# A change to a kernel

A Trainium2 kernel in Tile. Each change is traced through the code before it is run; then its result is given, and at the end why.

## The inputs

From the reference program:

~~~python
D_MODEL = 1024
BATCH = 1
SEQ = 1024
DEPTH = 1
D_MIX = D_MODEL
W_A = D_MIX // 2
HA_HEAD_DIM = 128
HA_HEADS = W_A // HA_HEAD_DIM
W_B = D_MIX - W_A
HB_HEAD_DIM = 64
HB_HEADS = W_B // HB_HEAD_DIM
HGRN_CHUNK = 64
DECAY_LORA = max(32, int(round(1.8 * W_B ** 0.5 / 32)) * 32)
AAA_LORA = max(32, int(round(1.8 * W_B ** 0.5 / 32)) * 32)
GATE_LORA = max(32, int(round(0.6 * W_B ** 0.8 / 32)) * 32)
N_HGRN_COLS = 4 * W_A
N_RWKV_COLS = 3 * W_B + DECAY_LORA + AAA_LORA + GATE_LORA
D_IN_PROJ = N_HGRN_COLS + N_RWKV_COLS
D_FF = ((8 * D_MODEL // 3 + 255) // 256) * 256
NORM_EPS = 1e-6
RWKV_GN_EPS = 64e-5
L2_EPS = 1e-12
kernel_name = 'hybrid_hgrn2_rwkv7_macaron'
_first_inputs = setup_inputs
~~~

The reference program's inputs, by name, type and shape:

~~~text
x: float32 [1, 1024, 1024]
ffn1_norm: float32 [1, 1024]
ffn1_w_gate: float32 [1, 1024, 2816]
ffn1_w_up: float32 [1, 1024, 2816]
ffn1_w_down: float32 [1, 2816, 1024]
mix_norm: float32 [1, 1024]
w_in: float32 [1, 1024, 3744]
hgrn_lb_logits: float32 [2, 512]
hgrn_out_norm: float32 [1, 512]
rwkv_shift_mu: float32 [1, 1696]
rwkv_w0: float32 [1, 512]
rwkv_w2: float32 [1, 32, 512]
rwkv_a0: float32 [1, 512]
rwkv_a2: float32 [1, 32, 512]
rwkv_g2: float32 [1, 96, 512]
rwkv_k_k: float32 [1, 512]
rwkv_k_a: float32 [1, 512]
rwkv_r_k: float32 [1, 8, 64]
rwkv_gn_w: float32 [1, 512]
rwkv_gn_b: float32 [1, 512]
w_out: float32 [1, 1024, 1024]
ffn2_norm: float32 [1, 1024]
ffn2_w_gate: float32 [1, 1024, 2816]
ffn2_w_up: float32 [1, 1024, 2816]
ffn2_w_down: float32 [1, 2816, 1024]
final_norm: float32 [1024]
~~~

## The kernel

This version passes the check below.

~~~python
import math
from contextlib import ExitStack
from types import SimpleNamespace
import concourse.bass as bass
import concourse.tile as tile
from concourse import mybir
from concourse._compat import with_exitstack
F32 = mybir.dt.float32
F32R = mybir.dt.float32r
U8 = mybir.dt.uint8
AF = mybir.ActivationFunctionType
ALU = mybir.AluOpType
P = 128
D = 1024
KD = 8
T = 1024
TB = 512
NB = T // TB
NF = 22
GROUPS = ((0, 4), (4, 4), (8, 4), (12, 4), (16, 3), (19, 3))
EPS = 1e-6
GN_EPS = 64e-5
C = 64
H = C // 2
NC = TB // C
CW = math.exp(-0.5)
NLOW = 64
NG = 96
AHEAD = 6000
RMS_AT = 4
SOON = 20000
COLS = {}
_n = 0
for _name, _w in (("n1", 8), ("nm", 8), ("n2", 8), ("nf", 8), ("lg", 8), ("onorm", 4), ("mu", 14),
                  ("w0", 4), ("a0", 4), ("k_k", 4), ("k_a", 4), ("r_k", 4), ("gn_w", 4), ("gn_b", 4)):
    COLS[_name] = (_n, _n + _w)
    _n += _w
NCOL = _n
def f32(ap):
    return ap.bitcast(F32)
class Half:
    def __init__(self, hi, lo):
        self.hi, self.lo = hi, lo
    def __getitem__(self, idx):
        return Half(self.hi[idx], self.lo[idx])
def split(E, raw, hi, lo):
    nc = E.nc
    nc.scalar.copy(out=hi, in_=raw)
    nc.vector.tensor_tensor(out=lo, in0=raw, in1=f32(hi), op=ALU.subtract)
    return Half(hi, lo)
def load_w(E, src, n):
    out = []
    with E.tc.high_priority(AHEAD):
        for i in range(0, n, 4):
            m = min(4, n - i) * P
            raw = E.wraw.tile([P, 512], F32, name="w_raw")
            E.nc.sync.dma_start(out=raw[:, :m], in_=src[:, i * P:i * P + m])
            hi = E.whl.tile([P, 512], F32R, name="w_hi")
            lo = E.whl.tile([P, 512], F32R, name="w_lo")
            w = split(E, raw[:, :m], hi[:, :m], lo[:, :m])
            out += [w[:, c:c + P] for c in range(0, m, P)]
    return out
def mm3(E, ps, pairs, at=None, hook=None):
    n = len(pairs)
    for i, (w, x) in enumerate(pairs):
        if i == at:
            hook()
        E.nc.tensor.matmul(ps, w.hi, x.hi, start=(i == 0), stop=False)
        E.nc.tensor.matmul(ps, w.hi, x.lo, start=False, stop=False)
        E.nc.tensor.matmul(ps, w.lo, x.hi, start=False, stop=(i == n - 1))
def psum(E):
    name = E.idle.pop(0) if E.idle else "psf"
    return getattr(E, name).tile([P, TB], F32, name=name)
def mix_rows(E, out, w, x, tile):
    hi, lo = tile(F32R), tile(F32R)
    s = split(E, x, hi, lo)
    E.nc.tensor.matmul(out, w, s.lo, start=True, stop=False)
    E.nc.tensor.matmul(out, w, s.hi, start=False, stop=True)
def rsqrt(E, out, in_, n, eps):
    E.nc.scalar.activation(out=out, in_=in_, func=AF.Sqrt, scale=1.0 / n, bias=eps)
    E.nc.vector.reciprocal(out=out, in_=out)
def rsqrt_act(E, out, in_, n, eps):
    E.nc.scalar.activation(out=out, in_=in_, func=AF.Ln, scale=1.0 / n, bias=eps)
    E.nc.scalar.activation(out=out, in_=out, func=AF.Exp, scale=-0.5)
def square_sum(E, xs):
    nc = E.nc
    with E.tc.high_priority(AHEAD):
        acc = None
        for k in range(KD):
            s = E.ft.tile([P, TB], F32, name="ft")
            nc.scalar.activation(out=s, in_=xs[k], func=AF.Square)
            if acc is not None:
                nc.vector.tensor_tensor(out=s, in0=acc, in1=s, op=ALU.add)
            acc = s
        hi, lo = (E.ft.tile([P, TB], F32R, name="ft") for _ in range(2))
        return split(E, acc, hi, lo)
def rstd_of(E, xs):
    nc = E.nc
    s = square_sum(E, xs)
    ps = E.psf.tile([P, TB], F32, name="psf")
    nc.tensor.matmul(ps, E.ones_r, s.lo, start=True, stop=False)
    nc.tensor.matmul(ps, E.ones_r, s.hi, start=False, stop=True)
    r = E.rs.tile([P, TB], F32, name="rs")
    with E.tc.high_priority(AHEAD):
        rsqrt(E, r, ps, D, E.eps)
    return r
def gain_split(E, xs, g, r=None):
    nc = E.nc
    out = []
    with E.tc.high_priority(AHEAD):
        for k in range(KD):
            hi = E.hp.tile([P, TB], F32R, name="h_hi")
            lo = E.hp.tile([P, TB], F32R, name="h_lo")
            if r is not None:
                h = E.ft.tile([P, TB], F32, name="ft")
                nc.vector.scalar_tensor_tensor(out=h, in0=xs[k], scalar=g[:, k:k + 1], in1=r, op0=ALU.mult, op1=ALU.mult)
                out.append(split(E, h, hi, lo))
                continue
            nc.scalar.activation(out=hi, in_=xs[k], func=AF.Copy, scale=g[:, k:k + 1])
            nc.vector.scalar_tensor_tensor(out=lo, in0=xs[k], scalar=g[:, k:k + 1], in1=f32(hi), op0=ALU.mult, op1=ALU.subtract)
            out.append(Half(hi, lo))
    return out
def ffn(E, xs, g, wgu, wdn, r=None, finish=None):
    nc = E.nc
    normed = r is not None
    h = gain_split(E, xs, g, r)
    wait = bool(E.idle)
    def rms():
        nonlocal r
        r = rstd_of(E, xs)
    def product(f, j, *at):
        w = load_w(E, wgu[f, :, j, :], KD)
        p = psum(E)
        mm3(E, p, list(zip(w, h)), *at)
        return p
    def gate(pg, pu, half):
        with E.tc.high_priority(AHEAD):
            s = E.ft.tile([P, TB], F32, name="ft")
            if normed:
                nc.scalar.activation(out=s, in_=pg, func=AF.Silu)
            else:
                nc.vector.tensor_tensor(out=s, in0=pg, in1=r, op=ALU.mult)
                nc.scalar.activation(out=s, in_=s, func=AF.Silu)
                nc.vector.tensor_tensor(out=s, in0=s, in1=r, op=ALU.mult)
            if half:
                nc.vector.scalar_tensor_tensor(out=s, in0=pu, scalar=0.5, in1=s, op0=ALU.mult, op1=ALU.mult)
            else:
                nc.vector.tensor_tensor(out=s, in0=pu, in1=s, op=ALU.mult)
            hi = E.ap.tile([P, TB], F32R, name="a_hi")
            lo = E.ap.tile([P, TB], F32R, name="a_lo")
            return split(E, s, hi, lo)
    late = []
    for f0, nf in GROUPS:
        a = []
        last = finish and f0 + nf == NF
        if last:
            w_last = finish.weights(E, wdn, f0, nf)
        for f in range(f0, f0 + nf):
            if wait and f == 1:
                late.append(product(f, 0, RMS_AT, rms))
            else:
                late += [product(f, j) for j in range(len(late) % 2, 2)]
            if wait and f == 0:
                continue
            if r is None:
                rms()
            a.append(gate(*late[:2], last))
            if wait and f == 1:
                late.append(product(f, 1))
                a.append(gate(*late[2:], last))
            late = []
        if last:
            finish(E, xs, a, w_last)
            return
        if f0 + nf < NF:
            late.append(product(f0 + nf, 0))
        for d in range(KD):
            w = load_w(E, wdn[d, :, f0 * P:(f0 + nf) * P], nf)
            p = E.psf.tile([P, TB], F32, name="psf")
            mm3(E, p, list(zip(w, a)))
            with E.tc.high_priority(AHEAD):
                nc.vector.scalar_tensor_tensor(out=xs[d], in0=p, scalar=0.5, in1=xs[d], op0=ALU.mult, op1=ALU.add)
class Finish:
    def __init__(self, nf_row, out):
        self.nf_row, self.out = nf_row, out
    def weights(self, E, wdn, f0, nf):
        nc = E.nc
        self.gain = []
        for h in range(2):
            t = E.ev.tile([P, TB + 1], F32, name="ev")[:, 0:TB]
            nc.sync.dma_start(out=t, in_=self.nf_row[:, h * TB:(h + 1) * TB].broadcast_to([P, TB]))
            self.gain.append(t)
        w = []
        with E.tc.high_priority(AHEAD):
            for h in range(2):
                for f in range(f0, f0 + nf):
                    raw = E.wraw.tile([P, 512], F32, name="w_raw")
                    nc.sync.dma_start(out=raw.rearrange("p (d c) -> p d c", c=P), in_=wdn[4 * h:4 * h + 4, :, f * P:(f + 1) * P].rearrange("d p c -> p d c"))
                    w.append(split(E, raw, E.sh.tile([P, TB], F32R, name="sh"), E.sr.tile([P, TB + 1], F32R, name="sr")[:, 0:TB]))
        return [w[:nf], w[nf:]]
    def __call__(self, E, xs, a, w):
        nc = E.nc
        E.idle = ["hq", "hq", "rq", "rq", "ry"]
        for t in range(TB // P):
            tok = slice(t * P, (t + 1) * P)
            ss = E.rw.tile([P, 2], F32, name="ff")
            y = []
            for h in range(2):
                p = psum(E)
                for d in range(4):
                    nc.tensor.matmul(p[:, d * P:(d + 1) * P], xs[4 * h + d][:, tok], E.ident, start=(d == 0), stop=False, is_transpose=True)
                for i, (x, m) in enumerate(zip(a, w[h])):
                    nc.tensor.matmul(p, x.hi[:, tok], m.hi, start=False, stop=False)
                    nc.tensor.matmul(p, x.lo[:, tok], m.hi, start=False, stop=False)
                    nc.tensor.matmul(p, x.hi[:, tok], m.lo, start=False, stop=(i == len(a) - 1))
                sq = E.rs.tile([P, TB], F32, name="rs")
                nc.scalar.activation(out=sq, in_=p, func=AF.Square, accum_out=ss[:, h:h + 1])
                o = E.ft.tile([P, TB], F32, name="ft")
                nc.vector.tensor_tensor(out=o, in0=p, in1=self.gain[h], op=ALU.mult)
                y.append(o)
            r = E.rw.tile([P, 1], F32, name="gf")
            nc.vector.tensor_tensor(out=r, in0=ss[:, 0:1], in1=ss[:, 1:2], op=ALU.add)
            rsqrt(E, r, r, D, E.eps)
            nc.scalar.activation(out=y[0], in_=y[0], func=AF.Copy, scale=r)
            nc.vector.tensor_scalar(out=y[1], in0=y[1], scalar1=r, scalar2=None, op0=ALU.mult)
            for h, q in enumerate((nc.scalar, nc.sync)):
                q.dma_start(out=self.out[tok, h * TB:(h + 1) * TB], in_=y[h])
def stack3(E, dst, raw, o, moving):
    nc = E.nc
    hi, lo, x = dst[o:o + 32], dst[32 - o:64 - o], dst[64:96]
    nc.scalar.copy(out=hi, in_=raw)
    if moving:
        nc.vector.tensor_tensor(out=lo, in0=raw, in1=f32(hi), op=ALU.subtract)
        nc.scalar.copy(out=x, in_=raw)
    else:
        nc.scalar.copy(out=lo, in_=raw)
        nc.vector.tensor_tensor(out=x, in0=raw, in1=f32(hi), op=ALU.subtract)
def project_in(E, b, xs, g, win, wlow, midway):
    nc = E.nc
    tc = E.tc
    h = gain_split(E, xs, g)
    def rms():
        nonlocal r
        r = rstd_of(E, xs)
    def proj(src, *at):
        w = load_w(E, src, KD)
        p = psum(E)
        mm3(E, p, list(zip(w, h)), *at)
        return p
    r = None
    low = [E.rw.tile([96, TB], F32R, name=f"low{i}") for i in range(2)]
    lraw = E.ev.tile([P, TB + 1], F32, name="ev")[0:NLOW, 0:TB]
    sgl = E.sr.tile([P, TB + 1], F32, name="sr")[0:NG, 0:TB]
    sg = [E.rw.tile([NG, TB], F32R, name=n) for n in ("sgh", "sgl")]
    ps = [proj(wlow[0]), proj(wlow[1]), proj(win[0], RMS_AT, rms)]
    for i, (dst, m) in enumerate(((lraw, NLOW), (sgl, NG))):
        p = ps[i]
        with tc.high_priority(AHEAD):
            e = E.ev.tile([P, TB + 1], F32, name="ev")
            nc.vector.tensor_tensor(out=e[0:m, 1:], in0=p[0:m], in1=r[0:m], op=ALU.mult)
            nc.gpsimd.tensor_copy(out=e[0:m, 0:1], in_=E.carry[0:m, b, 12 + i:13 + i])
            if b + 1 < NB:
                nc.gpsimd.tensor_copy(out=E.carry[0:m, b + 1, 12 + i:13 + i], in_=e[0:m, TB:TB + 1])
            shift(E, dst, e[0:m], 12 + i)
    with tc.high_priority(AHEAD):
        nc.scalar.activation(out=lraw[0:32], in_=lraw[0:32], func=AF.Tanh)
        nc.scalar.activation(out=sgl, in_=sgl, func=AF.Sigmoid)
        for i in range(2):
            stack3(E, low[i], lraw[32 * i:32 * i + 32], 32 * i, True)
        sg = split(E, sgl, *sg)
    pd = {}
    order = [n + str(j) for j in range(4) for n in "rkv"] + [n + str(j) for j in range(4) for n in "fiqg"]
    funcs = {"q": AF.Silu, "g": AF.Silu, "f": AF.Sigmoid}
    for ci, name in enumerate(order):
        p = proj(win[ci]) if ci else ps[2]
        if ci == len(order) - 6:
            ahead = midway()
        with tc.high_priority(AHEAD):
            e = E.ev.tile([P, TB + 1], F32, name="ev")
            nc.vector.tensor_tensor(out=e[:, 0:TB], in0=p, in1=r, op=ALU.mult)
            if name[0] in funcs:
                nc.scalar.activation(out=e[:, 0:TB], in_=e[:, 0:TB], func=funcs[name[0]])
            if name[0] in "rkv" and b + 1 < NB:
                nc.gpsimd.tensor_copy(out=E.carry[:, b + 1, ci:ci + 1], in_=e[:, TB - 1:TB])
            pd[name] = E.dram.tile([P, TB], F32, name="pd_" + name)
            nc.sync.dma_start(out=pd[name], in_=e[:, 0:TB])
    return low, sg, pd, ahead
def shift(E, dst, e, i):
    m = e.shape[0]
    E.nc.scalar.activation(out=dst, in_=e[:, 1:TB + 1], func=AF.Copy, scale=E.mu1[0:m, i:i + 1])
    E.nc.vector.scalar_tensor_tensor(out=dst, in0=e[:, 0:TB], scalar=E.mu[0:m, i:i + 1], in1=dst, op0=ALU.mult, op1=ALU.add)
def chunks(t):
    return t.rearrange("p (c s) -> p c s", s=C)
def hgrn_head(E, hd, pd, o_dst):
    nc = E.nc
    V, A, PE = nc.vector, nc.scalar, nc.tensor
    s2 = lambda dt=F32: E.sh.tile([P, TB], dt, name="sh")
    t4 = lambda t: t.rearrange("p (t f) -> p t f", f=P)
    def load(n):
        t = s2()
        nc.sync.dma_start(out=t, in_=pd[n + str(hd)])
        return t
    b = load("f")
    V.tensor_scalar(out=b, in0=b, scalar1=E.lb1[:, hd:hd + 1], scalar2=E.lb[:, hd:hd + 1], op0=ALU.mult, op1=ALU.add)
    k = s2()
    V.tensor_scalar(out=k, in0=b, scalar1=-1.0, scalar2=1.0, op0=ALU.mult, op1=ALU.add)
    A.activation(out=b, in_=b, func=AF.Ln)
    lf = b
    b = s2()
    V.tensor_tensor_scan(out=b, data0=E.scanm, data1=lf, initial=0.0, op0=ALU.mult, op1=ALU.add)
    vi = load("i")
    vp = E.hq.tile([P, 4, P], F32, name="hq")
    for t in range(4):
        PE.transpose(vp[:, t, :], vi[:, t * P:(t + 1) * P], E.ident)
    v = t4(s2())
    A.copy(out=v, in_=vp)
    d = s2()
    V.tensor_tensor(out=chunks(d), in0=chunks(b), in1=chunks(b)[:, :, H:H + 1].broadcast_to([P, NC, C]), op=ALU.subtract)
    e1 = s2()
    A.activation(out=e1, in_=d, func=AF.Exp)
    A.activation(out=d, in_=d, func=AF.Exp, scale=-1.0)
    qs = load("q")
    V.tensor_tensor(out=e1, in0=qs, in1=e1, op=ALU.mult)
    V.tensor_tensor(out=d, in0=k, in1=d, op=ALU.mult)
    sp = E.hq.tile([P, 4, P], F32, name="hq")
    for c in range(NC):
        t = c // 2
        o = (c % 2) * C
        PE.matmul(sp[o:o + C, t, o + H:o + C], d[:, c * C:(c + 1) * C], e1[:, c * C + H:(c + 1) * C], start=True, stop=True)
        PE.matmul(sp[o:o + H, t, o:o + H], d[:, c * C:c * C + H], e1[:, c * C:c * C + H], start=True, stop=True)
    for o in (0, C):
        V.copy_predicated(E.sc[o:o + C, :, o + H:o + C], E.mask_a[o:o + C, :, H:C], sp[o:o + C, :, o + H:o + C])
        V.copy_predicated(E.sc[o:o + H, :, o:o + H], E.mask_a[o:o + H, :, 0:H], sp[o:o + H, :, o:o + H])
    two = lambda t: t.rearrange("p (t h s) -> p t h s", h=2, s=C)
    at_ref, at_end = two(b)[:, :, :, H:H + 1], two(b)[:, :, :, C - 1:C]
    gf = E.rw.tile([P, 4, 2, 1], F32, name="gf")
    ff = E.rw.tile([P, 4, 2, 1], F32, name="ff")
    dd = E.rw.tile([P, 4, 2, 1], F32, name="dd")
    wx = E.rw.tile([P, 4, 1], F32, name="wx")
    dec = E.rw.tile([P, 4, 1], F32, name="dec")
    V.tensor_tensor(out=ff, in0=at_end, in1=at_ref, op=ALU.subtract)
    A.activation(out=gf, in_=at_ref, func=AF.Exp)
    A.activation(out=ff, in_=ff, func=AF.Exp)
    A.activation(out=dd, in_=at_end, func=AF.Exp)
    V.tensor_tensor(out=wx, in0=ff[:, :, 0, :], in1=gf[:, :, 1, :], op=ALU.mult)
    V.tensor_tensor(out=dec, in0=dd[:, :, 0, :], in1=dd[:, :, 1, :], op=ALU.mult)
    V.tensor_tensor(out=ff[:, :, 0, :], in0=ff[:, :, 0, :], in1=dd[:, :, 1, :], op=ALU.mult)
    V.tensor_tensor(out=gf[:, :, 1, :], in0=gf[:, :, 1, :], in1=dd[:, :, 0, :], op=ALU.mult)
    q2 = b.rearrange("p (x t s) -> p x t s", x=2, s=C)[:, 0]
    V.tensor_tensor(out=q2, in0=two(e1)[:, :, 1, :], in1=wx.broadcast_to([P, 4, C]), op=ALU.mult)
    xp = E.hq.tile([P, 4, C], F32, name="hq")
    for t in range(4):
        PE.matmul(xp[0:C, t, :], two(d)[:, t, 0, :], q2[:, t, :], start=True, stop=True)
    A.copy(out=E.sc[0:C, :, C:P], in_=xp[0:C])
    V.tensor_tensor(out=chunks(d), in0=chunks(d), in1=ff.rearrange("p t h x -> p (t h) x").broadcast_to([P, NC, C]), op=ALU.mult)
    V.tensor_tensor(out=chunks(e1), in0=chunks(e1), in1=gf.rearrange("p t h x -> p (t h) x").broadcast_to([P, NC, C]), op=ALU.mult)
    kp = E.hq.tile([P, 4, P], F32, name="hq")
    for t in range(4):
        PE.transpose(kp[:, t, :], d[:, t * P:(t + 1) * P], E.ident)
    kt = t4(s2())
    A.copy(out=kt, in_=kp)
    S = t4(s2())
    V.tensor_copy(out=S[:, 0, :], in_=E.S[hd])
    up = E.hq.tile([P, 4, P], F32, name="hq")
    for t in range(4):
        PE.matmul(up[:, t, :], kt[:, t, :], v[:, t, :], start=True, stop=True)
    for t in range(4):
        V.scalar_tensor_tensor(out=S[:, t + 1, :] if t < 3 else E.S[hd], in0=S[:, t, :], scalar=dec[:, t, :],
                               in1=up[:, t, :], op0=ALU.mult, op1=ALU.add)
    o = E.hq.tile([P, TB], F32, name="hq")
    for t in range(4):
        PE.matmul(o[:, t * P:(t + 1) * P], v[:, t, :], E.sc[:, t, :], start=True, stop=False)
        PE.matmul(o[:, t * P:(t + 1) * P], S[:, t, :], e1[:, t * P:(t + 1) * P], start=False, stop=True)
    sq = s2()
    A.activation(out=sq, in_=o, func=AF.Square)
    ss = E.hq.tile([P, TB], F32, name="hq")
    mix_rows(E, ss, E.ones_r, sq, s2)
    rsqrt(E, sq, ss, P, E.eps)
    V.tensor_tensor(out=sq, in0=o, in1=sq, op=ALU.mult)
    gs = load("g")
    V.scalar_tensor_tensor(out=sq, in0=sq, scalar=E.onorm[:, hd:hd + 1], in1=gs, op0=ALU.mult, op1=ALU.mult)
    nc.sync.dma_start(out=o_dst, in_=sq)
def rwkv_pair(E, b, j, jj, pd, low, g):
    nc = E.nc
    V, A, PE = nc.vector, nc.scalar, nc.tensor
    s2 = lambda dt=F32: E.sr.tile([P, TB + 1], dt, name="sr")
    s3 = lambda dt: s2(dt)[:, 0:TB]
    tk = lambda t: t[:, 0:TB]
    col = lambda t: t[:, j:j + 1]
    def load(i):
        ci = 3 * j + i
        e = s2()
        nc.sync.dma_start(out=e[:, 1:], in_=pd["rkv"[i] + str(j)])
        nc.gpsimd.tensor_copy(out=e[:, 0:1], in_=E.carry[:, b, ci:ci + 1])
        t = s2()
        shift(E, tk(t), e, ci)
        return tk(t)
    zp = E.rq.tile([P, TB], F32, name="rq")
    PE.matmul(zp, E.w3[0][:, j * P:(j + 1) * P], low[0], start=True, stop=True)
    ap = E.rq.tile([P, TB], F32, name="rq")
    PE.matmul(ap, E.w3[1][:, j * P:(j + 1) * P], low[1], start=True, stop=True)
    sw = tk(s2())
    A.activation(out=sw, in_=zp, func=AF.Sigmoid, bias=col(E.w0))
    asg = tk(s2())
    A.activation(out=asg, in_=ap, func=AF.Sigmoid, bias=col(E.a0))
    kx = load(1)
    sq = tk(s2())
    A.activation(out=sq, in_=kx, func=AF.Square, scale=col(E.k_k))
    ss = E.rq.tile([P, TB], F32, name="rq")
    mix_rows(E, ss, E.bones_r, sq, s3)
    V.tensor_scalar(out=sq, in0=ss, scalar1=1e-24, scalar2=None, op0=ALU.max)
    A.activation(out=sq, in_=sq, func=AF.Sqrt)
    V.reciprocal(out=sq, in_=sq)
    kp = tk(s2())
    V.tensor_scalar(out=kp, in0=asg, scalar1=-1.0, scalar2=col(E.k_a), op0=ALU.add, op1=ALU.mult)
    V.scalar_tensor_tensor(out=kp, in0=kp, scalar=1.0, in1=kx, op0=ALU.add, op1=ALU.mult)
    V.scalar_tensor_tensor(out=kx, in0=kx, scalar=col(E.k_k), in1=sq, op0=ALU.mult, op1=ALU.mult)
    V.tensor_tensor(out=asg, in0=kx, in1=asg, op=ALU.mult)
    cs = sq
    V.tensor_tensor_scan(out=cs, data0=E.scanm, data1=sw, initial=0.0, op0=ALU.mult, op1=ALU.add)
    A.activation(out=sw, in_=cs, func=AF.Exp, scale=-CW)
    V.scalar_tensor_tensor(out=g.ra[:, jj, :, 1, 1:C], in0=chunks(kx)[:, :, 1:C], scalar=-1.0, in1=chunks(sw)[:, :, 0:C - 1], op0=ALU.mult, op1=ALU.mult)
    V.tensor_scalar(out=g.ra[:, jj, :, 1, 0:1], in0=chunks(kx)[:, :, 0:1], scalar1=-1.0, scalar2=None, op0=ALU.mult)
    A.activation(out=cs, in_=cs, func=AF.Exp, scale=CW)
    V.tensor_copy(out=g.wc[:, jj, :], in_=chunks(sw)[:, :, C - 1])
    bk = E.t4.tile([P, NC, 2, C], F32, name="t4")
    V.tensor_tensor(out=bk[:, :, 1, :], in0=chunks(asg), in1=chunks(cs), op=ALU.mult)
    V.tensor_tensor(out=bk[:, :, 0, :], in0=chunks(kp), in1=chunks(cs), op=ALU.mult)
    r = load(0)
    V.tensor_tensor(out=g.ra[:, jj, :, 0, :], in0=chunks(r), in1=chunks(sw), op=ALU.mult)
    V.scalar_tensor_tensor(out=kp, in0=kp, scalar=col(E.r_k), in1=r, op0=ALU.mult, op1=ALU.mult)
    bs = E.rq.tile([P, TB], F32, name="rq")
    mix_rows(E, bs, E.bones_r, kp, s3)
    v = load(2)
    V.tensor_tensor(out=kp, in0=bs, in1=v, op=ALU.mult)
    nc.sync.dma_start(out=g.bonus[jj], in_=kp)
    for hf in range(2):
        c0 = hf * 4
        for hh in range(2):
            gp = E.rq.tile([P, 4, P], F32, name="rq")
            r = slice(hh * C, hh * C + C)
            for c in range(4):
                PE.matmul(gp[:, c, :], bk[r, c0 + c, :, :], g.ra[r, jj, c0 + c, :, :], start=True, stop=True)
            V.copy_predicated(E.gram[:, jj, hh, c0:c0 + 4, :], E.mask_b, gp)
        tp = E.rq.tile([P, 4, P], F32, name="rq")
        for c in range(4):
            PE.transpose(tp[:, c, :], bk[:, c0 + c, :, :], E.ident)
        A.copy(out=g.bkt[:, c0:c0 + 4, jj, :], in_=tp)
    vp = E.rq.tile([P, 4, P], F32, name="rq")
    for c in range(4):
        PE.transpose(vp[:, c, :], v[:, c * P:(c + 1) * P], E.ident)
    for i in range(2):
        A.copy(out=g.uv.rearrange("p (c i) j s -> p i c j s", i=2)[0:C, i, :, jj, :], in_=vp[i * C:i * C + C])
def rwkv_solve(E):
    nc = E.nc
    V, A, PE = nc.vector, nc.scalar, nc.tensor
    G = E.gram.rearrange("p j h c t -> p (j h c) t")
    lamd = E.dram.tile([64, H, H], F32, name="lamd")
    for bl in range(2):
        o = C + bl * H
        nc.sync.dma_start(out=lamd[bl * 32:bl * 32 + 32].rearrange("u s t -> s u t"), in_=G[o:o + H, :, o:o + H])
    lam = E.t4.tile([64, H, H], F32, name="t4")
    nc.sync.dma_start(out=lam, in_=lamd)
    th = E.t4.tile([64, H, H], F32, name="t4")
    V.memset(th, 0.0)
    V.memset(th.rearrange("u s t -> u (s t)")[:, 0:H * H:H + 1], 1.0)
    stmp = E.sr.tile([P, TB + 1], F32, name="sr")[0:64, 0:256]
    for i in range(H - 1):
        n = H - 1 - i
        sh = [64, i + 1, n]
        tmp = stmp[:, :(i + 1) * n].rearrange("u (s t) -> u s t", t=n)
        V.tensor_tensor(out=tmp, in0=th[:, 0:i + 1, i:i + 1].broadcast_to(sh), in1=lam[:, i:i + 1, i + 1:H].broadcast_to(sh), op=ALU.mult)
        V.tensor_tensor(out=th[:, 0:i + 1, i + 1:H], in0=th[:, 0:i + 1, i + 1:H], in1=tmp, op=ALU.add)
    V.tensor_copy(out=lam[0:32], in_=th[0:32].rearrange("u s t -> u t s"))
    thd = E.dram.tile([2, 2, 2, NC, H, H], F32, name="thd")
    t1d = E.dram.tile([32, H, H], F32, name="t1d")
    nc.sync.dma_start(out=thd.rearrange("b j h c s t -> (b j h c) s t"), in_=th)
    nc.sync.dma_start(out=t1d, in_=lam[0:32])
    t11 = []
    for jj in range(2):
        t = E.sr.tile([P, TB + 1], F32, name="sr")[C:C + H, 0:TB].rearrange("t (u s) -> t u s", s=H)
        nc.sync.dma_start(out=t, in_=t1d[jj * 16:jj * 16 + 16].rearrange("u t s -> t u s"))
        t11.append(t.rearrange("t (h c) s -> t h c s", h=2))
    for hh in range(2):
        for bl in range(2):
            o = hh * C + bl * H
            for jj in range(2):
                nc.sync.dma_start(out=E.theta[o:o + H, jj, :, bl * H:bl * H + H], in_=thd[bl, jj, hh].rearrange("c s t -> s c t"))
    w1 = E.rq.tile([P, 2, NC, H], F32, name="rq")
    w1s = E.sr.tile([P, TB + 1], F32, name="sr")[:, 0:TB].rearrange("p (j c s) -> p j c s", j=2, c=NC)
    for jj in range(2):
        for c in range(NC):
            for hh in range(2):
                o = hh * C + H
                PE.matmul(w1[o:o + H, jj, c, :], E.gram[C:C + H, jj, hh, c, C + H:P], t11[jj][:, hh, c, :], start=True, stop=True, tile_position=(C, o))
    A.copy(out=w1s[H:C], in_=w1[H:C])
    V.tensor_copy(out=w1s[C + H:P], in_=w1[C + H:P])
    x = E.rq.tile([P, 2, NC, H], F32, name="rq")
    for jj in range(2):
        for c in range(NC):
            for hh in range(2):
                o = hh * C
                PE.matmul(x[o:o + H, jj, c, :], w1s[o + H:o + C, jj, c, :], E.theta[o + H:o + C, jj, c, H:C], start=True, stop=True, tile_position=(o + H, o))
    A.copy(out=E.theta[0:H, :, :, H:C], in_=x[0:H])
    V.tensor_copy(out=E.theta[C:C + H, :, :, H:C], in_=x[C:C + H])
def rwkv_chain(E, M, g):
    nc = E.nc
    V, A, PE = nc.vector, nc.scalar, nc.tensor
    ra, bkt, uv = g.ra, g.bkt, g.uv
    for hf in range(2):
        yp = E.ry.tile([P, 2, 4 * C], F32, name="ry")
        for c in range(4):
            cc = hf * 4 + c
            z = E.rq.tile([P, 2, C], F32, name="rq")
            for jj in range(2):
                for hh in range(2):
                    o = hh * C
                    r = slice(o, o + C)
                    PE.matmul(z[r, jj, :], ra[r, jj, cc, 1, :], M[r, jj, :], start=True, stop=False, tile_position=(o, o))
                    PE.matmul(z[r, jj, :], E.gram[:, jj, hh, cc, C:P], uv[:, cc, jj, r], start=False, stop=True, tile_position=(0, o))
            A.copy(out=E.zbd[0:C, :, 0, :], in_=z[0:C])
            V.tensor_copy(out=E.zbd[C:P, :, 1, :], in_=z[C:P])
            u = E.rq.tile([P, 2, P], F32, name="rq")
            for jj in range(2):
                PE.matmul(u[C:P, jj, :], E.theta[:, jj, cc, :], E.zbd[:, jj, :, :], start=True, stop=True, tile_position=(0, C))
            A.copy(out=uv[C:P, cc, :, :], in_=u[C:P])
            m = E.rq.tile([P, 2, C], F32, name="rq")
            for jj in range(2):
                for hh in range(2):
                    r = slice(hh * C, hh * C + C)
                    PE.matmul(m[r, jj, :], bkt[:, cc, jj, r], uv[:, cc, jj, r], start=True, stop=True, tile_position=(0, hh * C))
            for jj in range(2):
                for hh in range(2):
                    o = hh * C
                    r = slice(o, o + C)
                    yo = yp[r, jj, c * C:(c + 1) * C]
                    PE.matmul(yo, uv[:, cc, jj, r], E.gram[:, jj, hh, cc, 0:C], start=True, stop=False, tile_position=(0, o))
                    PE.matmul(yo, M[r, jj, :], ra[r, jj, cc, 0, :], start=False, stop=True, tile_position=(o, o))
            Mn = E.rm.tile([P, 2, C], F32, name="mst")
            V.tensor_tensor(out=Mn, in0=m, in1=M, op=ALU.add)
            V.tensor_tensor(out=Mn, in0=Mn, in1=g.wc[:, :, cc:cc + 1].broadcast_to([P, 2, C]), op=ALU.mult)
            M = Mn
        A.copy(out=g.y[:, :, hf * 4 * C:(hf + 1) * 4 * C], in_=yp)
    return M
def rwkv_post(E, j, y, sgl, bonus, o_dst):
    nc = E.nc
    V, A, PE = nc.vector, nc.scalar, nc.tensor
    s2 = lambda dt=F32: E.sr.tile([P, TB + 1], dt, name="sr")[:, 0:TB]
    bo = s2()
    nc.sync.dma_start(out=bo, in_=bonus)
    yc = E.ry.tile([P, TB], F32, name="ry")
    mix_rows(E, yc, E.cent_r, y, s2)
    sq = s2()
    A.activation(out=sq, in_=yc, func=AF.Square)
    var = E.rq.tile([P, TB], F32, name="rq")
    mix_rows(E, var, E.bones_r, sq, s2)
    rsqrt(E, sq, var, C, E.epsg)
    V.tensor_tensor(out=sq, in0=yc, in1=sq, op=ALU.mult)
    V.tensor_scalar(out=sq, in0=sq, scalar1=E.gn_w[:, j:j + 1], scalar2=E.gn_b[:, j:j + 1], op0=ALU.mult, op1=ALU.add)
    V.tensor_tensor(out=sq, in0=sq, in1=bo, op=ALU.add)
    gp = E.rq.tile([P, TB], F32, name="rq")
    mm3(E, gp, [(E.g2[:, j * P:(j + 1) * P], sgl)])
    V.tensor_tensor(out=sq, in0=gp, in1=sq, op=ALU.mult)
    nc.sync.dma_start(out=o_dst, in_=sq)
def mixer(E, b, low, sgl, pd, od):
    nc = E.nc
    for gi in range(2):
        g = SimpleNamespace(
            ra=E.rw.tile([P, 2, NC, 2, C], F32, name="ra"),
            bkt=E.rw.tile([P, NC, 2, P], F32, name="bkt"),
            uv=E.rw.tile([P, NC, 2, P], F32, name="uv"),
            wc=E.rw.tile([P, 2, NC], F32, name="wc"),
            bonus=[E.dram.tile([P, TB], F32, name=f"bonus{jj}") for jj in range(2)])
        g.y = g.ra.rearrange("p j c x s -> p j (c x s)")[:, :, 0:TB]
        nc.gpsimd.memset(g.uv[C:P], 0.0)
        for jj in range(2):
            rwkv_pair(E, b, 2 * gi + jj, jj, pd, low, g)
        with E.tc.high_priority(SOON):
            rwkv_solve(E)
            E.M[gi] = rwkv_chain(E, E.M[gi], g)
        for jj in range(2):
            j = 2 * gi + jj
            rwkv_post(E, j, g.y[:, jj, :], sgl, g.bonus[jj], od[4 + j])
        for hd in (2 * gi, 2 * gi + 1):
            hgrn_head(E, hd, pd, od[hd])
def out_operands(E, od):
    nc = E.nc
    o = []
    with E.tc.high_priority(AHEAD):
        for k in range(KD):
            t = E.ft.tile([P, TB], F32, name="ft")
            nc.sync.dma_start(out=t, in_=od[k])
            hi = E.hp.tile([P, TB], F32R, name="h_hi")
            lo = E.hp.tile([P, TB], F32R, name="h_lo")
            o.append(split(E, t, hi, lo))
    return o
def project_out(E, o, xpark, wout, midway):
    nc = E.nc
    xs = []
    for d in range(KD):
        w = load_w(E, wout[d], KD)
        p = psum(E)
        mm3(E, p, list(zip(w, o)))
        if d == 0:
            midway()
        with E.tc.high_priority(AHEAD):
            x = E.xp.tile([P, TB], F32, name="x")
            nc.sync.dma_start(out=x, in_=xpark[d])
            nc.vector.tensor_tensor(out=x, in0=p, in1=x, op=ALU.add)
            xs.append(x)
    return xs
def constants(E, w2a2, g2):
    nc = E.nc
    V, G = nc.vector, nc.gpsimd
    k = E.const
    E.ones = k.tile([P, P], F32, name="ones")
    V.memset(E.ones, 1.0)
    E.eps = k.tile([P, 1], F32, name="eps")
    V.memset(E.eps, EPS)
    E.epsg = k.tile([P, 1], F32, name="epsg")
    V.memset(E.epsg, GN_EPS)
    E.mu1 = k.tile([P, 14], F32, name="mu1")
    V.tensor_scalar(out=E.mu1, in0=E.mu, scalar1=-1.0, scalar2=1.0, op0=ALU.mult, op1=ALU.add)
    E.carry = k.tile([P, NB, 14], F32, name="carry")
    G.memset(E.carry, 0.0)
    E.ident = k.tile([P, P], F32, name="ident")
    G.affine_select(out=E.ident, in_=E.ones, pattern=[[1, P]], compare_op=ALU.is_equal, fill=0.0, base=0, channel_multiplier=-1)
    bones = E.sh.tile([P, TB], F32, name="sh")[:, 0:P]
    G.memset(bones, 0.0)
    for o in (0, C):
        G.memset(bones[o:o + C, o:o + C], 1.0)
    E.cent_r, E.bones_r, E.ones_r = (k.tile([P, P], F32R, name=n) for n in ("cent_r", "bones_r", "ones_r"))
    V.scalar_tensor_tensor(out=E.cent_r, in0=bones, scalar=-1.0 / C, in1=E.ident, op0=ALU.mult, op1=ALU.add)
    V.tensor_copy(out=E.bones_r, in_=bones)
    V.tensor_copy(out=E.ones_r, in_=E.ones)
    E.scanm = k.tile([P, TB], F32, name="scanm")
    G.memset(E.scanm, 1.0)
    G.memset(chunks(E.scanm)[:, :, 0:1], 0.0)
    E.mask_a = k.tile([P, 4, C], U8, name="mask_a")
    E.mask_b = k.tile([P, 4, P], U8, name="mask_b")
    on = E.ones.rearrange("p (x f) -> p x f", x=1).broadcast_to([P, 4, P])
    t = E.sh.tile([P, TB], F32, name="sh").rearrange("p (t f) -> p t f", f=P)
    for r in (slice(0, C), slice(C, P)):
        G.affine_select(out=t[r, :, 0:C], in_=on[r, :, 0:C], pattern=[[0, 4], [1, C]], compare_op=ALU.is_ge, fill=0.0, base=0, channel_multiplier=-1)
        G.affine_select(out=t[r, :, C:P], in_=on[r, :, C:P], pattern=[[0, 4], [1, C]], compare_op=ALU.is_gt, fill=0.0, base=0, channel_multiplier=-1)
    V.tensor_copy(out=E.mask_a, in_=t[:, :, 0:C])
    V.tensor_copy(out=E.mask_b, in_=t)
    E.sc = k.tile([P, 4, P], F32, name="sc")
    G.memset(E.sc, 0.0)
    E.gram = k.tile([P, 2, 2, NC, P], F32, name="gram")
    G.memset(E.gram, 0.0)
    E.theta = k.tile([P, 2, NC, C], F32, name="theta")
    G.memset(E.theta, 0.0)
    E.zbd = k.tile([P, 2, 2, C], F32, name="zbd")
    G.memset(E.zbd, 0.0)
    wraw = E.sh.tile([P, TB], F32, name="sh")[0:64]
    nc.sync.dma_start(out=wraw, in_=w2a2)
    E.w3 = [k.tile([96, 512], F32R, name=f"w3{i}") for i in range(2)]
    for i in range(2):
        stack3(E, E.w3[i], wraw[32 * i:32 * i + 32], 32 * i, False)
    raw = E.sh.tile([P, TB], F32, name="sh")[0:NG]
    nc.sync.dma_start(out=raw, in_=g2)
    E.g2 = split(E, raw, k.tile([NG, 512], F32R, name="g2h"), k.tile([NG, 512], F32R, name="g2l"))
    S = k.tile([P, 4, P], F32, name="S")
    G.memset(S, 0.0)
    E.S = [S[:, h, :] for h in range(4)]
    E.M = []
    for gi in range(2):
        m = E.rm.tile([P, 2, C], F32, name="mst")
        G.memset(m, 0.0)
        E.M.append(m)
def lower_bound(E):
    nc = E.nc
    V = nc.vector
    k = E.const
    m = k.tile([P, 4], F32, name="lbm")
    V.tensor_tensor(out=m, in0=E.lg[:, 0:4], in1=E.lg[:, 4:8], op=ALU.max)
    e = k.tile([P, 2, 4], F32, name="lbe")
    for i in range(2):
        V.tensor_tensor(out=e[:, i, :], in0=E.lg[:, 4 * i:4 * i + 4], in1=m, op=ALU.subtract)
    nc.scalar.activation(out=e, in_=e, func=AF.Exp)
    V.tensor_tensor(out=m, in0=e[:, 0, :], in1=e[:, 1, :], op=ALU.add)
    V.reciprocal(out=m, in_=m)
    E.lb = k.tile([P, 4], F32, name="lb")
    V.tensor_tensor(out=E.lb, in0=e[:, 0, :], in1=m, op=ALU.mult)
    E.lb1 = k.tile([P, 4], F32, name="lb1")
    V.tensor_scalar(out=E.lb1, in0=E.lb, scalar1=-1.0, scalar2=1.0, op0=ALU.mult, op1=ALU.add)
@with_exitstack
def tile_hybrid_macaron(ctx: ExitStack, tc: tile.TileContext, x, cols, wgu1, wd1, win, wlow, w2a2, g2, wout, wgu2, wd2, nf_row, out, out_last):
    nc = tc.nc
    def pool(name, bufs, **kw):
        return ctx.enter_context(tc.tile_pool(name=name, bufs=bufs, **kw))
    PS = bass.MemoryType.PSUM
    E = SimpleNamespace(
        nc=nc, tc=tc, const=pool("const", 1), wraw=pool("wraw", 5), whl=pool("whl", 3), ft=pool("ft", 3), rs=pool("rs", 2),
        hp=pool("hp", 8), ap=pool("ap", 4), xp=pool("xp", 8),
        ev=pool("ev", 2), rw=pool("rw", 1), rm=pool("rm", 4), t4=pool("t4", 2), sh=pool("sh", 6), sr=pool("sr", 6),
        psf=pool("psf", 3, space=PS), hq=pool("hq", 2, space=PS), rq=pool("rq", 2, space=PS), ry=pool("ry", 1, space=PS),
        dram=pool("dram", 2, space=bass.MemoryType.DRAM), idle=[])
    def load_x(b):
        xs = []
        for k in range(KD):
            t = E.xp.tile([P, TB], F32, name="x")
            with tc.high_priority(AHEAD if b == 0 else 0):
                (nc.scalar if b + k == 0 else nc.sync).dma_start(out=t, in_=x[:, k, b * TB:(b + 1) * TB])
            xs.append(t)
        return xs
    def front(b, xs, r):
        E.idle = [] if b else ["hq", "hq"]
        ffn(E, xs, E.n1, wgu1, wd1, r)
        park = []
        for k in range(KD):
            t = E.dram.tile([P, TB], F32, name=f"park{k}")
            nc.sync.dma_start(out=t, in_=xs[k])
            park.append(t)
        def following():
            if b + 1 == NB:
                return None
            nxt = load_x(b + 1)
            return nxt, rstd_of(E, nxt)
        E.idle = ["hq", "hq"]
        return park, project_in(E, b, xs, E.nm, win, wlow, following)
    def final(b, xs):
        r = rstd_of(E, xs)
        with tc.high_priority(AHEAD):
            for k in range(KD):
                o = E.ft.tile([P, TB], F32, name="ft")
                nc.vector.scalar_tensor_tensor(out=o, in0=xs[k], scalar=E.nf[:, k:k + 1], in1=r, op0=ALU.mult, op1=ALU.mult)
                nc.sync.dma_start(out=out[:, k, b * TB:(b + 1) * TB], in_=o)
    vec = E.const.tile([P, NCOL], F32, name="vec")
    nc.scalar.dma_start(out=vec, in_=cols)
    for n, (lo, hi) in COLS.items():
        setattr(E, n, vec[:, lo:hi])
    nxt = load_x(0), None
    constants(E, w2a2, g2)
    ods = [[E.dram.tile([P, TB], F32, name=f"od{k}") for k in range(KD)] for b in range(NB)]
    parks = []
    for b in range(NB):
        park, (low, sgl, pd, nxt) = front(b, *nxt)
        parks.append(park)
        if b == 0:
            lower_bound(E)
        mixer(E, b, low, sgl, pd, ods[b])
    xs = None
    for b in range(NB):
        o = out_operands(E, ods[b])
        E.idle = ["hq", "hq"] if b else []
        xs = project_out(E, o, parks[b], wout, lambda: b and final(b - 1, xs))
        E.idle = ["rq", "rq"] if b else []
        ffn(E, xs, E.n2, wgu2, wd2, finish=Finish(nf_row, out_last) if b + 1 == NB else None)
def _pack(inp):
    import numpy as np
    g = {k: np.asarray(v) for k, v in inp.items()}
    ct = np.ascontiguousarray
    ks = lambda w: w.reshape(KD, P, w.shape[1]).transpose(1, 0, 2)
    def colchunks(w):
        n = w.shape[1] // P
        return w.reshape(KD, P, n, P).transpose(2, 1, 0, 3)
    def gu(a, b):
        return ct(np.stack([colchunks(a), colchunks(b)], 2).reshape(NF, P, 2, KD * P))
    def dn(w):
        return ct(w.reshape(NF, P, KD, P).transpose(2, 1, 0, 3).reshape(KD, P, NF * P))
    w = g["w_in"][0]
    at = {"q": 0, "f": 512, "i": 1024, "g": 1536, "r": 2048, "k": 2560, "v": 3072}
    order = [(n, j) for j in range(4) for n in "rkv"] + [(n, j) for j in range(4) for n in "fiqg"]
    win = ct(np.stack([ks(w[:, at[n] + j * P:at[n] + (j + 1) * P]).reshape(P, KD * P) for n, j in order]))
    lo = 2048 + 1536
    wlow = np.zeros((2, P, KD, P), np.float32)
    wlow[0, :, :, 0:NLOW] = ks(w[:, lo:lo + NLOW])
    wlow[1, :, :, 0:NG] = ks(w[:, lo + NLOW:lo + NLOW + NG])
    wlow = wlow.reshape(2, P, KD * P)
    vec = np.zeros((P, NCOL), np.float32)
    def put(name, v):
        a, z = COLS[name]
        vec[:, a:z] = v.reshape(z - a, P).T
    put("n1", g["ffn1_norm"][0])
    put("nm", g["mix_norm"][0])
    put("n2", g["ffn2_norm"][0])
    put("nf", g["final_norm"])
    put("lg", g["hgrn_lb_logits"])
    put("onorm", g["hgrn_out_norm"][0])
    mu = g["rwkv_shift_mu"][0]
    a = COLS["mu"][0]
    for j in range(4):
        for i in range(3):
            vec[:, a + 3 * j + i] = mu[i * 512 + j * P:i * 512 + (j + 1) * P]
    vec[0:NLOW, a + 12] = mu[1536:1536 + NLOW]
    vec[0:NG, a + 13] = mu[1536 + NLOW:]
    for n in ("w0", "a0", "k_k", "k_a", "r_k", "gn_w", "gn_b"):
        put(n, g["rwkv_" + n][0])
    return {
        "x": ct(g["x"][0].T.reshape(KD, P, T).transpose(1, 0, 2)),
        "cols": vec,
        "wgu1": gu(g["ffn1_w_gate"][0], g["ffn1_w_up"][0]),
        "wd1": dn(g["ffn1_w_down"][0]),
        "win": win,
        "wlow": wlow,
        "w2a2": ct(np.concatenate([g["rwkv_w2"][0], g["rwkv_a2"][0]], 0)),
        "g2": ct(g["rwkv_g2"][0]),
        "wout": ct(colchunks(g["w_out"][0]).reshape(KD, P, KD * P)),
        "wgu2": gu(g["ffn2_w_gate"][0], g["ffn2_w_up"][0]),
        "wd2": dn(g["ffn2_w_down"][0]),
        "nf_row": ct(g["final_norm"].reshape(1, D)),
    }
_INS = ["x", "cols", "wgu1", "wd1", "win", "wlow", "w2a2", "g2", "wout", "wgu2", "wd2", "nf_row"]
def kernel(**inputs):
    import numpy as _np
    import concourse.bacc as _bacc
    from concourse.bass_utils import run_bass_kernel_spmd as _run
    packed = _pack(inputs)
    nc = _bacc.Bacc("TRN2", target_bir_lowering=False, num_devices=1)
    arrays, args = {}, []
    for name in _INS:
        a = packed[name]
        arrays[f"in_{name}_dram"] = a
        args.append(nc.dram_tensor(f"in_{name}_dram", a.shape, mybir.dt.from_np(a.dtype), kind="ExternalInput").ap())
    args.append(nc.dram_tensor("out_0_dram", (P, KD, T - TB), F32, kind="ExternalOutput").ap())
    args.append(nc.dram_tensor("out_1_dram", (TB, D), F32, kind="ExternalOutput").ap())
    with tile.TileContext(nc) as tc:
        tile_hybrid_macaron(tc, *args)
    r = _run(nc, [arrays], core_ids=[0])
    y = r.results[0]["out_0_dram"].transpose(1, 0, 2).reshape(D, T - TB).T
    return _np.concatenate([y, r.results[0]["out_1_dram"]], 0).reshape(1, T, D)
~~~

## The check

Each version is built for the chip and then run in the instruction-level simulator with its race detector on. The run must end, and the outputs must be finite and agree with the reference within bounds. A version can fail by a data race, a semaphore race, a deadlock, NaN or inf, wrong values, a read of memory that it has not written, or a refusal by the build. The simulator fills memory that was never written with NaN and refuses most reads of bytes that still belong to an earlier tile. Tile gives a tile its slot at its first write; tiles of one tag take their slots in the order in which the code first writes them, while other ready work may be reordered; a deadlock over slots is found when the kernel is built. The race detector takes semaphore waits and drains, with what follows from them, as order. Queue order serves between TensorE's matmuls and transposes, except in the row-tile case below; on another engine it does not order a compute instruction's write after an earlier compute instruction's read, whatever the distance. It also counts as data races, when nothing orders them, two engines on one PSUM bank and 32-partition quadrant, reads included; two matmuls from different row tiles of one tiling mode into one bank and quadrant; and two Pool instructions in which different Q7 cores both read or both write the same 16 partitions, the cores being counted from each operand's start partition. A wait on an engine's compute instruction covers its earlier compute instructions. Most reads of SBUF or PSUM bytes last written under another tensor's name are refused, padding included.

## Change 1, to the kernel above

~~~diff
--- before.py
+++ after.py
@@ -26,6 +26,8 @@
 CW = math.exp(-0.5)
 NLOW = 64
 NG = 96
+NTOK = 256
+TOK_AT = 1
 AHEAD = 6000
 RMS_AT = 4
 SOON = 20000
@@ -48,17 +50,20 @@
     nc.scalar.copy(out=hi, in_=raw)
     nc.vector.tensor_tensor(out=lo, in0=raw, in1=f32(hi), op=ALU.subtract)
     return Half(hi, lo)
+def load_piece(E, src):
+    m = src.shape[1]
+    with E.tc.high_priority(AHEAD):
+        raw = E.wraw.tile([P, 512], F32, name="w_raw")
+        E.nc.sync.dma_start(out=raw[:, :m], in_=src)
+        hi = E.whl.tile([P, 512], F32R, name="w_hi")
+        lo = E.whl.tile([P, 512], F32R, name="w_lo")
+        return split(E, raw[:, :m], hi[:, :m], lo[:, :m])
 def load_w(E, src, n):
     out = []
-    with E.tc.high_priority(AHEAD):
-        for i in range(0, n, 4):
-            m = min(4, n - i) * P
-            raw = E.wraw.tile([P, 512], F32, name="w_raw")
-            E.nc.sync.dma_start(out=raw[:, :m], in_=src[:, i * P:i * P + m])
-            hi = E.whl.tile([P, 512], F32R, name="w_hi")
-            lo = E.whl.tile([P, 512], F32R, name="w_lo")
-            w = split(E, raw[:, :m], hi[:, :m], lo[:, :m])
-            out += [w[:, c:c + P] for c in range(0, m, P)]
+    for i in range(0, n, 4):
+        m = min(4, n - i) * P
+        w = load_piece(E, src[:, i * P:i * P + m])
+        out += [w[:, c:c + P] for c in range(0, m, P)]
     return out
 def mm3(E, ps, pairs, at=None, hook=None):
     n = len(pairs)
@@ -98,8 +103,8 @@
     nc = E.nc
     s = square_sum(E, xs)
     ps = E.psf.tile([P, TB], F32, name="psf")
-    nc.tensor.matmul(ps, E.ones_r, s.lo, start=True, stop=False)
-    nc.tensor.matmul(ps, E.ones_r, s.hi, start=False, stop=True)
+    nc.tensor.matmul(ps, E.ones_r, s.hi, start=True, stop=False)
+    nc.tensor.matmul(ps, E.ones_r, s.lo, start=False, stop=True)
     r = E.rs.tile([P, TB], F32, name="rs")
     with E.tc.high_priority(AHEAD):
         rsqrt(E, r, ps, D, E.eps)
@@ -235,29 +240,61 @@
     else:
         nc.scalar.copy(out=lo, in_=raw)
         nc.vector.tensor_tensor(out=x, in0=raw, in1=f32(hi), op=ALU.subtract)
-def project_in(E, b, xs, g, win, wlow, midway):
+def project_in(E, b, xs, g, win, wtok, midway):
     nc = E.nc
     tc = E.tc
     h = gain_split(E, xs, g)
-    def rms():
-        nonlocal r
-        r = rstd_of(E, xs)
-    def proj(src, *at):
-        w = load_w(E, src, KD)
-        p = psum(E)
-        mm3(E, p, list(zip(w, h)), *at)
-        return p
-    r = None
     low = [E.rw.tile([96, TB], F32R, name=f"low{i}") for i in range(2)]
     lraw = E.ev.tile([P, TB + 1], F32, name="ev")[0:NLOW, 0:TB]
     sgl = E.sr.tile([P, TB + 1], F32, name="sr")[0:NG, 0:TB]
     sg = [E.rw.tile([NG, TB], F32R, name=n) for n in ("sgh", "sgl")]
-    ps = [proj(wlow[0]), proj(wlow[1]), proj(win[0], RMS_AT, rms)]
+    pd = {"i": E.dram.tile([TB, 512], F32, name="pd_i")}
+    def tokens(w_cols, n, banks, at=None, hook=None):
+        each = TB // P // len(banks)
+        ps = [getattr(E, name).tile([P, TB], F32, name=name) for name in banks]
+        ps = [p[:, i * n:(i + 1) * n] for p in ps for i in range(each)]
+        for k in range(KD):
+            if k == at:
+                hook()
+            w = load_piece(E, w_cols[:, k * n:(k + 1) * n])
+            for t, p in enumerate(ps):
+                x = h[k][:, t * P:(t + 1) * P]
+                opens, closes = k == 0 and t % each == 0, k == KD - 1 and t % each == each - 1
+                nc.tensor.matmul(p, x.hi, w.hi, start=opens, stop=False)
+                nc.tensor.matmul(p, x.lo, w.hi, start=False, stop=False)
+                nc.tensor.matmul(p, x.hi, w.lo, start=False, stop=closes)
+        return ps
+    def evacuate(p, t, c, dst):
+        n = p.shape[1]
+        e = E.ft.tile([P, TB], F32, name="ft")[:, 0:n]
+        nc.scalar.activation(out=e, in_=p, func=AF.Copy, scale=rt[:, t:t + 1])
+        nc.sync.dma_start(out=pd["i"][t * P:(t + 1) * P, dst:dst + n - c], in_=e[:, c:n])
+        return e
+    def rms():
+        nonlocal r
+        r = rstd_of(E, xs)
+    r = None
+    first = tokens(wtok[:, 0:KD * NTOK], NTOK, ("hq", "hq"))
+    second = tokens(wtok[:, KD * NTOK:], 512 + NLOW + NG - NTOK, ("rq", "rq", "ry", "psf"), TOK_AT, rms)
+    rp = E.hq.tile([P, TB], F32, name="hq")[:, 0:4]
+    for t in range(4):
+        nc.tensor.matmul(rp[:, t:t + 1], r[:, t * P:(t + 1) * P], E.ident[:, 0:1], start=True, stop=True)
+    rt = E.rw.tile([P, 4], F32, name="rt")
+    lows = [E.psf.tile([P, TB], F32, name="psf") for _ in range(2)]
+    with tc.high_priority(AHEAD):
+        nc.vector.tensor_copy(out=rt, in_=rp)
+        for t, p in enumerate(first):
+            e = evacuate(p, t, NLOW + NG, 0)
+            for i in range(2):
+                nc.tensor.transpose(lows[i][:, t * P:(t + 1) * P], e[:, i * P:(i + 1) * P], E.ident)
+        for t, p in enumerate(second):
+            evacuate(p, t, 0, NTOK - NLOW - NG)
+    parts = (((lows[0][P - 32:P], 0, 32), (lows[1][0:32], 32, NLOW)), ((lows[0][0:NG], 0, NG),))
     for i, (dst, m) in enumerate(((lraw, NLOW), (sgl, NG))):
-        p = ps[i]
         with tc.high_priority(AHEAD):
             e = E.ev.tile([P, TB + 1], F32, name="ev")
-            nc.vector.tensor_tensor(out=e[0:m, 1:], in0=p[0:m], in1=r[0:m], op=ALU.mult)
+            for p, o, z in parts[i]:
+                nc.scalar.copy(out=e[o:z, 1:], in_=p)
             nc.gpsimd.tensor_copy(out=e[0:m, 0:1], in_=E.carry[0:m, b, 12 + i:13 + i])
             if b + 1 < NB:
                 nc.gpsimd.tensor_copy(out=E.carry[0:m, b + 1, 12 + i:13 + i], in_=e[0:m, TB:TB + 1])
@@ -268,11 +305,11 @@
         for i in range(2):
             stack3(E, low[i], lraw[32 * i:32 * i + 32], 32 * i, True)
         sg = split(E, sgl, *sg)
-    pd = {}
-    order = [n + str(j) for j in range(4) for n in "rkv"] + [n + str(j) for j in range(4) for n in "fiqg"]
+    order = [n + str(j) for j in range(4) for n in "rkv"] + [n + str(j) for j in range(4) for n in "fqg"]
     funcs = {"q": AF.Silu, "g": AF.Silu, "f": AF.Sigmoid}
     for ci, name in enumerate(order):
-        p = proj(win[ci]) if ci else ps[2]
+        p = psum(E)
+        mm3(E, p, list(zip(load_w(E, win[ci], KD), h)))
         if ci == len(order) - 6:
             ahead = midway()
         with tc.high_priority(AHEAD):
@@ -308,12 +345,8 @@
     lf = b
     b = s2()
     V.tensor_tensor_scan(out=b, data0=E.scanm, data1=lf, initial=0.0, op0=ALU.mult, op1=ALU.add)
-    vi = load("i")
-    vp = E.hq.tile([P, 4, P], F32, name="hq")
-    for t in range(4):
-        PE.transpose(vp[:, t, :], vi[:, t * P:(t + 1) * P], E.ident)
     v = t4(s2())
-    A.copy(out=v, in_=vp)
+    nc.sync.dma_start(out=v, in_=pd["i"].rearrange("(t p) c -> p t c", p=P)[:, :, hd * P:(hd + 1) * P])
     d = s2()
     V.tensor_tensor(out=chunks(d), in0=chunks(b), in1=chunks(b)[:, :, H:H + 1].broadcast_to([P, NC, C]), op=ALU.subtract)
     e1 = s2()
@@ -686,7 +719,7 @@
     E.lb1 = k.tile([P, 4], F32, name="lb1")
     V.tensor_scalar(out=E.lb1, in0=E.lb, scalar1=-1.0, scalar2=1.0, op0=ALU.mult, op1=ALU.add)
 @with_exitstack
-def tile_hybrid_macaron(ctx: ExitStack, tc: tile.TileContext, x, cols, wgu1, wd1, win, wlow, w2a2, g2, wout, wgu2, wd2, nf_row, out, out_last):
+def tile_hybrid_macaron(ctx: ExitStack, tc: tile.TileContext, x, cols, wgu1, wd1, win, wtok, w2a2, g2, wout, wgu2, wd2, nf_row, out, out_last):
     nc = tc.nc
     def pool(name, bufs, **kw):
         return ctx.enter_context(tc.tile_pool(name=name, bufs=bufs, **kw))
@@ -719,7 +752,7 @@
             nxt = load_x(b + 1)
             return nxt, rstd_of(E, nxt)
         E.idle = ["hq", "hq"]
-        return park, project_in(E, b, xs, E.nm, win, wlow, following)
+        return park, project_in(E, b, xs, E.nm, win, wtok, following)
     def final(b, xs):
         r = rstd_of(E, xs)
         with tc.high_priority(AHEAD):
@@ -762,13 +795,11 @@
         return ct(w.reshape(NF, P, KD, P).transpose(2, 1, 0, 3).reshape(KD, P, NF * P))
     w = g["w_in"][0]
     at = {"q": 0, "f": 512, "i": 1024, "g": 1536, "r": 2048, "k": 2560, "v": 3072}
-    order = [(n, j) for j in range(4) for n in "rkv"] + [(n, j) for j in range(4) for n in "fiqg"]
+    order = [(n, j) for j in range(4) for n in "rkv"] + [(n, j) for j in range(4) for n in "fqg"]
     win = ct(np.stack([ks(w[:, at[n] + j * P:at[n] + (j + 1) * P]).reshape(P, KD * P) for n, j in order]))
     lo = 2048 + 1536
-    wlow = np.zeros((2, P, KD, P), np.float32)
-    wlow[0, :, :, 0:NLOW] = ks(w[:, lo:lo + NLOW])
-    wlow[1, :, :, 0:NG] = ks(w[:, lo + NLOW:lo + NLOW + NG])
-    wlow = wlow.reshape(2, P, KD * P)
+    wtok = ks(np.concatenate([w[:, lo + NLOW:lo + NLOW + NG], w[:, lo:lo + NLOW], w[:, at["i"]:at["i"] + 512]], 1))
+    wtok = ct(np.concatenate([wtok[:, :, :NTOK].reshape(P, -1), wtok[:, :, NTOK:].reshape(P, -1)], 1))
     vec = np.zeros((P, NCOL), np.float32)
     def put(name, v):
         a, z = COLS[name]
@@ -794,7 +825,7 @@
         "wgu1": gu(g["ffn1_w_gate"][0], g["ffn1_w_up"][0]),
         "wd1": dn(g["ffn1_w_down"][0]),
         "win": win,
-        "wlow": wlow,
+        "wtok": wtok,
         "w2a2": ct(np.concatenate([g["rwkv_w2"][0], g["rwkv_a2"][0]], 0)),
         "g2": ct(g["rwkv_g2"][0]),
         "wout": ct(colchunks(g["w_out"][0]).reshape(KD, P, KD * P)),
@@ -802,7 +833,7 @@
         "wd2": dn(g["ffn2_w_down"][0]),
         "nf_row": ct(g["final_norm"].reshape(1, D)),
     }
-_INS = ["x", "cols", "wgu1", "wd1", "win", "wlow", "w2a2", "g2", "wout", "wgu2", "wd2", "nf_row"]
+_INS = ["x", "cols", "wgu1", "wd1", "win", "wtok", "w2a2", "g2", "wout", "wgu2", "wd2", "nf_row"]
 def kernel(**inputs):
     import numpy as _np
     import concourse.bacc as _bacc
~~~

### Trace

1. Hunks in order.
- Constants `NTOK = 256` and `TOK_AT = 1` are added.
- `load_piece` is factored out of `load_w`. It uses tags `w_raw`, `w_hi` and `w_lo`, and `load_w` calls it.
- `rstd_of` swaps the order of the `s.hi` and `s.lo` matmuls in one `psf` bank.
- `project_in` drops `proj` and `wlow`. It adds `tokens`, `evacuate`, `rp` (tag `hq`), `rt` (pool `rw`), `lows` (two `psf`), `parts` and the DRAM tile `pd_i` [512, 512].
- The carry section now fills `e` by ScalarE copies out of `lows`.
- `order` loses "i" and chunk 0 takes the ordinary path.
- `hgrn_head` loads `v` from `pd["i"]` by DMA and drops the `vi` load and the `vp` transposes.
- `_pack`, `_INS` and the signatures replace `wlow` by `wtok`.

2. Weight packing. The concatenated width is 96 + 64 + 512 = 672. `ks` gives [128, 8, 672]. The two parts are [128, 8*256 = 2048] and [128, 8*416 = 3328], each k-major. `wtok[:, 0:KD * NTOK]` sliced at `k * n` with n = 256 gives piece k. The second call has n = 512 + 64 + 96 - 256 = 416, and its last slice ends at 3328. `load_piece` takes m = 256 or 416, both under 512. The packing is consistent.

3. `load_w` after refactoring. For n = 8 it runs i = 0 and i = 4 with m = 512. For n = 3 it runs m = 384. Writes and order are as before, and the slices are taken outside the priority block, which issues nothing.

4. `rstd_of`: does the swap break the group? `s.hi` opens with `start=True` and `s.lo` closes. Both halves are written by `split` beforehand, so only rounding order changes.

5. `tokens`, first call. `banks = ("hq", "hq")`, so `each` = 4 // 2 = 2. Two `hq` tiles are made, each cut into columns 0:256 and 256:512.
- k = 0, t = 0: `opens` is true, which clears the bits of the whole bank.
- k = 0, t = 1: `start=False` meets clear bits and overwrites. The Trainium skill's PSUM page describes this as a sound idiom when columns are disjoint.
- k = 0, t = 2 opens the second bank.
- k = 4: all accumulate.
- k = 7: stop is set for t = 1 and t = 3 only. The same page says `last_mm` has no observable effect on hardware.

Stationary `x.hi` is [128, 128 tokens], moving `w.hi` is [128, 256], and the output is [128, 256]. The values are right.

6. `tokens`, second call. There are four banks, `each` = 1, and 416 columns fit in 512. It takes both `rq` slots, the one `ry` slot and one `psf` slot. At k = 1 `rms` takes a second `psf` slot, released after `rsqrt`. `ft` has three slots, and `square_sum` rotates through them with every reader already issued in the chain. There is no cycle here.

7. `rp`, by slots. The line is `rp = E.hq.tile([P, TB], F32, name="hq")[:, 0:4]`. Pool `hq` is `pool("hq", 2, space=PS)`. The tiles of this tag in write order are `first` bank A, `first` bank B, then `rp`. Both slots are in use when `rp` gets its first write, by `nc.tensor.matmul(rp[:, t:t + 1], r[:, t * P:(t + 1) * P], E.ident[:, 0:1], ...)`. So `rp` waits for A (or B) to be released.

8. Who releases A? Its readers are `evacuate(p, t, NLOW + NG, 0)` for t = 0 and 1, whose instruction is `nc.scalar.activation(out=e, in_=p, func=AF.Copy, scale=rt[:, t:t + 1])`. B is read the same way for t = 2 and 3. There is no other reader of `first`. Each activation reads `rt`, and `rt` is written only by `nc.vector.tensor_copy(out=rt, in_=rp)`. That copy needs the `rp` matmuls, which need a slot of `hq`.

9. Could anything open the ring? The question is whether `rp` could take another slot or tag. The tag is the name "hq" in all three, and they come from the same pool object `E.hq`. `first` keeps views of both tiles, and both are read after `rt`. Could the evacuations be reordered ahead of `rp`? They depend on `rt` by data, so priority cannot help. Could `rp` be written before bank B? Tiles of one tag are first written in code order, so no. The PSUM pools add up to 3 + 2 + 2 + 1 = 8 banks, so no spare exists. The cycle is closed: slot A or B → evacuate → `rt` → `rp` → slot. It occurs in the first block, on every schedule.

10. Remaining `psf` use. `second` holds one slot and `lows` takes two. The `rstd_of` slot is free once `r` is written, so three slots suffice without a cycle.

11. Values of `rp`. out[m, 0] = sum over k of r[k, t*128 + m] * ident[k, 0] = r[0, t*128 + m]. `r` is equal over partitions because of `ones_r`. The values would be right.

12. `evacuate` ranges. First: `e[:, 160:256]` goes to `pd_i` columns 0:96. Second: 416 columns go to 96:512. All of `pd_i` is covered. Transposed, `lows[0]` holds g-lora on partitions 0:96 and low 0:32 on 96:128. `lows[1][0:32]` holds low 32:64. `parts` matches this. The ScalarE copies start at 96→0, 0→32 and 0→0, and the first two span 32 partitions each. `e[0:m, 1:]` is fully written before `shift`, and column 0 comes from `carry`.

13. `hgrn_head`. `v` becomes [p, t, c] = token t*128 + p, the layout the removed transposes gave. The DMA writes all of it. Removing "i" leaves carry columns 0 to 11 on the `rkv` chunks. `len(order)` is 24 and `midway` runs at 18, in range. Host and kernel orders agree.

14. Weighing. Layouts, accumulation bits and ranges hold. The one fault is the slot cycle of steps 7 to 9, which does not depend on timing and would be met while the kernel is built, before any value exists. The forecast is a deadlock over the two `hq` slots.

Verdict before the run: it deadlocks (chance of passing: 3 in 100).

### Result

The version deadlocked.

~~~text
DeadlockException: Deadlock detected!
Tile uv_5427 (needed by I-5431, InstMemset from kernel.py::608) is waiting for a slot of tag 'uv' (without tag= or offset=, a tile's tag is its name) of pool 'rw' (bufs=1); all of that tag's slots are held by uv_4529.
Tile x_12386 (needed by I-12387, InstDMACopy from kernel.py::641) is waiting for a slot of tag 'x' (without tag= or offset=, a tile's tag is its name) of pool 'xp' (bufs=8); all of that tag's slots are held by x_4251, x_4253, x_4255, x_4257, x_4259, x_4261, x_4263, x_4265.
Tile hq_3394 (needed by I-3395, InstMatmult from kernel.py::281) is waiting for a slot of tag 'hq' (without tag= or offset=, a tile's tag is its name) of pool 'hq' (bufs=2); all of that tag's slots are held by hq_3067, hq_3068.
Tile w_hi_3509 (needed by I-3511, InstTensorCopy from kernel.py::50) is waiting for a slot of tag 'w_hi' (without tag= or offset=, a tile's tag is its name) of pool 'whl' (bufs=3); all of that tag's slots are held by w_hi_3461, w_hi_3467, w_hi_3503.
Tile w_raw_3627 (needed by I-3628, InstDMACopy from kernel.py::57) is waiting for a slot of tag 'w_raw' (without tag= or offset=, a tile's tag is its name) of pool 'wraw' (bufs=5); all of that tag's slots are held by w_raw_3507, w_raw_3543, w_raw_3549, w_raw_3585, w_raw_3591.
If the tiles on a line above must be live at the same time, raise bufs= for their tag or give some of them another tag.
  line 850, in kernel: with tile.TileContext(nc) as tc:
~~~

## Trying a fix

Steps 7 to 9 found it: `hq_3394`, `rp`, waits for its first matmul I-3395 while `hq_3067` and `hq_3068`, the tiles of `first`, hold both slots until evacuations that need `rt` from `rp`. The repair must give `rp` a slot that frees without `rt`; `psf` has one.

~~~diff
--- before.py
+++ after.py
@@ -277,5 +277,5 @@
     first = tokens(wtok[:, 0:KD * NTOK], NTOK, ("hq", "hq"))
     second = tokens(wtok[:, KD * NTOK:], 512 + NLOW + NG - NTOK, ("rq", "rq", "ry", "psf"), TOK_AT, rms)
-    rp = E.hq.tile([P, TB], F32, name="hq")[:, 0:4]
+    rp = E.psf.tile([P, TB], F32, name="psf")[:, 0:4]
     for t in range(4):
         nc.tensor.matmul(rp[:, t:t + 1], r[:, t * P:(t + 1) * P], E.ident[:, 0:1], start=True, stop=True)
~~~

The `psf` tiles are written as `second[3]`, the `rstd_of` bank, `rp`, then the two `lows`. The third slot takes `rp`; `rsqrt` frees the second for `lows[0]`, and the copy into `rt` frees the third for `lows[1]`. None of these releases waits on `lows`, and PSUM stays at 8 banks. SBUF stays tight near 206 of 208 KiB, and later code was never run, so a hidden fault remains possible. Chance of passing: 88 in 100.

The patched version passed the check.

The pass shows that no deadlock over slots is left, and that the slot ring hid no second fault that the check can see; the patched version was not run on a chip. The patch cures the fault and keeps the whole change. If `lows[1]` takes the slot of `rp`, it waits for the copy into `rt`, but its transposes already need that copy through `e`, which is scaled by `rt`. The SBUF total in the forecast is an estimate that no message prints.

## Why change 1 failed

The rule that decides the case is in the message: a tile's first write waits for a slot of its tag. That this wait can never end follows from the data dependences in the code, which neither priority nor reordering changes.

Before the change no two live `hq` tiles both needed a later `hq` tile for their release. In `hgrn_head` the last read of `o` needs a value computed from the later `ss`, but `o` holds only one slot and `ss` can take the other. The first two banks of `project_in` were read with `in1=r[0:m]`, and `r` came through `psf`.

On a chip. The build stops while the instructions are being ordered, so no program exists and nothing reaches a chip.

The trace in hindsight. The forecast of the trace was right, and steps 7 to 9 decided it.

Recounted: the width is 96 + 64 + 512 = 672, split 256 + 416, the parts are 2048 and 3328 wide, `pd_i` is covered by columns 0:96 and 96:512, the PSUM banks sum to 8, and `order` has 24 entries.

The patched version keeps the packing, the accumulation flags, the `lows` ranges and the new `v` load, and it passed with them together; no run tested one of them alone. Step 10 counted `psf` without `rp`; the patched version shows that three slots also serve with it.

To carry over. When a change adds a tile to a tag whose slots are all held by live tiles, list the readers that release those slots and check that at least one slot comes free without waiting, through data or through another slot, for the new tile.
